# A change to a kernel

A Trainium2 kernel in Tile for eight cores. Each change is traced through the code before it is run; then its result is given, and at the end why.

## The inputs

From the reference program:

~~~python
D_MODEL = 1024
BATCH = 1
SEQ = 256
DEPTH = 1
HEAD_DIM = 64
N_HEADS = D_MODEL // HEAD_DIM
N_HEADS_MOBA = N_HEADS // 2
N_HEADS_DIL = N_HEADS - N_HEADS_MOBA
MOBA_BLOCK = 256
MOBA_TOPK = 3
Q_BLOCK = 128
DILATED_BRANCHES = ((128, 1), (512, 4), (2048, 16))
D_FF = ((8 * D_MODEL // 3 + 255) // 256) * 256
ROPE_THETA = 10000.0
RMS_EPS = 1e-6
NEG_INF = -1e30
ATTN_SCALE = 1.0 / math.sqrt(HEAD_DIM)
kernel_name = "hybrid_moba_dilated_parallel_heads"
_drawn_inputs = setup_float32
def setup_float32(seed: int = 0) -> dict:
    key = jax.random.key(0)
    ks = jax.random.split(key, 12)
    f32 = jnp.float32
    x = jax.random.normal(ks[0], (BATCH, SEQ, D_MODEL), f32)
    attn_norm = 1.0 + 0.02 * jax.random.normal(ks[1], (D_MODEL,), f32)
    w_in = jax.random.normal(ks[2], (D_MODEL, 3 * D_MODEL), f32) * D_MODEL ** -0.5
    moba_out_norm = 1.0 + 0.02 * jax.random.normal(ks[3], (N_HEADS_MOBA * HEAD_DIM,), f32)
    dil_out_norm = 1.0 + 0.02 * jax.random.normal(ks[4], (N_HEADS_DIL * HEAD_DIM,), f32)
    w_out = jax.random.normal(ks[5], (D_MODEL, D_MODEL), f32) * D_MODEL ** -0.5
    ffn_norm = 1.0 + 0.02 * jax.random.normal(ks[6], (D_MODEL,), f32)
    w_gate = jax.random.normal(ks[7], (D_MODEL, D_FF), f32) * D_MODEL ** -0.5
    w_up = jax.random.normal(ks[8], (D_MODEL, D_FF), f32) * D_MODEL ** -0.5
    w_down = jax.random.normal(ks[9], (D_FF, D_MODEL), f32) * D_FF ** -0.5
    final_norm = 1.0 + 0.02 * jax.random.normal(ks[10], (D_MODEL,), f32)
    return {"x": x, "attn_norm": attn_norm, "w_in": w_in,
            "moba_out_norm": moba_out_norm, "dil_out_norm": dil_out_norm,
            "w_out": w_out, "ffn_norm": ffn_norm, "w_gate": w_gate,
            "w_up": w_up, "w_down": w_down, "final_norm": final_norm}
def setup_float32(seed=0):
    import zlib
    import numpy as np
    out = dict(_drawn_inputs(seed))
    spreads = {}
    factors = {'moba_out_norm': 5.565, 'dil_out_norm': 5.325, 'ffn_norm': 4.907, 'final_norm': 2.935}
    for name, (base, spread) in spreads.items():
        noise = np.random.default_rng([zlib.crc32(name.encode()), seed]).standard_normal(out[name].shape)
        drawn = base * np.exp(spread * noise) if base else spread * noise
        out[name] = __import__('jax').numpy.asarray(drawn.astype(out[name].dtype))
    for name, factor in factors.items():
        out[name] = (out[name] * factor).astype(out[name].dtype)
    return out
def setup_inputs():
    return {k: jnp.asarray(v).astype(jnp.bfloat16) for k, v in setup_float32(0).items()}
~~~

## The kernel

This version passes the check below.

~~~python
import math
import numpy as np
import ml_dtypes
import concourse.bass as bass
import concourse.tile as tile
from concourse import mybir
BF = mybir.dt.bfloat16
F32 = mybir.dt.float32
ALU = mybir.AluOpType
ACTF = mybir.ActivationFunctionType
AX = mybir.AxisListType
ENG = mybir.EngineType
CORES = ("core_a", "core_b", "hbm")
EPS = 1e-6
def input_shard_spec():
    return {
        "w_out": (None, CORES),
        "w_gate": (None, CORES),
        "w_up": (None, CORES),
        "w_down": (CORES, None),
        "moba_out_norm": (("core_b", "hbm"),),
        "dil_out_norm": (("core_b", "hbm"),),
        "ffn_norm": (CORES,),
        "final_norm": (CORES,),
    }
def _rope_table():
    inv = (np.float32(10000.0) ** (-np.arange(0, 64, 2, dtype=np.float32) / np.float32(64))).astype(np.float32)
    ang = inv[:, None] * np.arange(256, dtype=np.float32)[None, :]
    cos, sin = np.cos(ang), np.sin(ang)
    c = np.concatenate([cos, cos, cos, cos], axis=0)
    s = np.concatenate([sin, -sin, sin, -sin], axis=0)
    t = np.stack([c, s], axis=1).reshape(128, 2, 2, 128).transpose(2, 0, 1, 3)
    return np.ascontiguousarray(t.reshape(2, 128, 256)).astype(ml_dtypes.bfloat16)
def _perms():
    ident = np.eye(128)
    e = np.arange(128)
    perm = np.zeros((128, 128))
    perm[e ^ 32, e] = 1.0
    return np.concatenate([ident, perm], axis=1).astype(ml_dtypes.bfloat16)
def _masks():
    q = np.arange(256)[:, None]
    k = np.arange(256)[None, :]
    rel = q - k
    causal = rel >= 0
    moba = np.where(causal, 0.0, -1e30)
    w = (causal & (rel <= 128)).astype(np.float64) + (causal & (rel % 4 == 0)) + (causal & (rel % 16 == 0))
    dil = np.where(w > 0, np.log(np.maximum(w, 1.0)), -1e30)
    both = []
    for i, m in enumerate((moba, dil)):
        m = m[128:]
        hi = m.astype(ml_dtypes.bfloat16)
        lo = np.where(m < -1.0, 0.0, m - hi.astype(np.float64)).astype(ml_dtypes.bfloat16)
        sel = np.zeros((128, 2))
        sel[:, i] = 1.0
        both.append(np.concatenate([hi, lo, sel.astype(ml_dtypes.bfloat16)], axis=1))
    return np.stack([both[0]] * 4 + [both[1]] * 4)
def kernel(tc, ins, outs):
    nc = tc.nc
    V, S, T, G = nc.vector, nc.scalar, nc.tensor, nc.gpsimd
    x, w_in = ins["x"], ins["w_in"]
    out = outs[0]
    rope_d = nc.inline_tensor(_rope_table(), name="rope_table")
    perm_d = nc.inline_tensor(_perms(), name="perm_table")
    mask_d = nc.inline_tensor(_masks(), name="mask_table")
    with tc.sbuf_pool(name="sb", bufs=1) as sb, tc.psum_pool(name="ps", bufs=8) as psp:
        def st(shape, dt, name):
            return sb.tile(shape, dt, name=name, tag=name)
        def pt(shape, dt, name):
            return psp.tile(shape, dt, name=name, tag="ps")
        allO = [st([128, 8, 128], BF, f"allO{b}") for b in range(2)]
        allS = [st([128, 8, 2], F32, f"allS{b}") for b in range(2)]
        allX = [st([128, 8, 128], BF, f"allX{b}") for b in range(2)]
        allXs = [st([128, 9, 1], F32, f"allXs{b}") for b in range(2)]
        allY = [st([128, 2, 8, 64], BF, f"allY{b}") for b in range(2)]
        allZ = [st([128, 2, 8, 64], BF, f"allZ{b}") for b in range(2)]
        allZs = [st([128, 9, 2], F32, f"allZs{b}") for b in range(2)]
        shared = [t[:] for t in allO + allX] + [t[:, :, 0:1] for t in allS] + [t[:, 0:8, :] for t in allXs + allZs]
        shared += [t[:, k] for t in allY + allZ for k in range(2)]
        with tc.manual_schedule(engines={ENG.PE, ENG.Activation, ENG.DVE, ENG.Pool, ENG.SP}), \
                tc.collective(replica_groups=[list(range(8))], shared_outs=shared, sems=18) as cc:
            cst = st([128, 2, 128], BF, "cst")
            pid = nc.sync.partition_id()
            x0 = st([128, 1024], BF, "x0")
            x1 = st([128, 1024], BF, "x1")
            xt = [x0, x1]
            S.dma_start(out=x0[:], in_=x[0, 0:128, :])
            avec = st([8, 128], BF, "avec")
            S.dma_start(out=avec[:], in_=ins["attn_norm"][:].rearrange("(c p) -> c p", p=128))
            S.dma_start(out=cst[:].rearrange("p a n -> p (a n)"), in_=perm_d[:, :])
            rope = [st([128, 2, 128], BF, f"rope{b}") for b in range(2)]
            ident, perm = cst[:, 0, :], cst[:, 1, :]
            zz = st([128, 128], BF, "zz")
            V.memset(zz[:], 0.0)
            def warm(n):
                dps = pt([128, 512], F32, "dps")
                for _ in range(n):
                    T.matmul(dps[:], lhsT=zz[:], rhs=zz[:].unsqueeze(1).to_broadcast([128, 4, 128]), start=True, stop=True)
            dmy = st([128, 1], F32, "dmy")
            S.activation(dmy[:], zz[:, 0:1], ACTF.Exp)
            ones = st([128, 128], BF, "ones")
            V.memset(ones[:], 1.0)
            nhalf = st([128, 2], F32, "nhalf")
            G.memset(nhalf[:], -0.5)
            permP = st([128, 2, 2, 128], BF, "permP")
            V.memset(permP[:], 0.0)
            vx = [st([128, 2, 192], BF, f"vx{b}") for b in range(2)]
            act = [st([128, 3, 128], BF, f"act{b}") for b in range(2)]
            wd = st([128, 3, 1024], BF, "wd")
            for b in range(2):
                G.memset(vx[b][:], 0.0)
                G.memset(act[b][:, 2, 96:128], 0.0)
                G.memset(allXs[b][:, 8:9, :], EPS)
                G.memset(allS[b][:, :, 1:2], EPS / 4)
                G.memset(allZs[b][:, 8:9, :], EPS / 2)
            win = st([128, 8, 3, 128], BF, "win")
            win_v = w_in[:, :].rearrange("(c p) (t n) -> p c t n", p=128, t=3)
            for c in range(0, 8, 4):
                for t in range(2):
                    nc.sync.dma_start(out=win[:, c:c + 4, t, :], in_=win_v[:, c:c + 4, t, bass.ds(pid * 128, 128)])
                if c == 0:
                    nc.sync.dma_start(out=rope[0][:].rearrange("p a n -> p (a n)"), in_=rope_d[0, :, :])
            nc.sync.dma_start(out=x1[:], in_=x[0, 128:256, :])
            mtab = st([128, 514], BF, "mtab")
            nc.sync.dma_start(out=mtab[:], in_=mask_d[bass.ds(pid, 1), :, :].rearrange("a p n -> p (a n)"))
            nc.sync.dma_start(out=win[:, :, 2, :], in_=win_v[:, :, 2, bass.ds(pid * 128, 128)])
            nc.sync.dma_start(out=rope[1][:].rearrange("p a n -> p (a n)"), in_=rope_d[1, :, :])
            ovec = st([3, 128], BF, "ovec")
            nc.sync.dma_start(out=ovec[0:1, :], in_=ins["moba_out_norm"][:].unsqueeze(0))
            nc.sync.dma_start(out=ovec[1:2, :], in_=ins["dil_out_norm"][:].unsqueeze(0))
            nc.sync.dma_start(out=ovec[2:3, :], in_=ins["ffn_norm"][:].unsqueeze(0))
            wout = st([128, 8, 128], BF, "wout")
            nc.sync.dma_start(out=wout[:], in_=ins["w_out"][:, :].rearrange("(c p) n -> p c n", p=128))
            xown = st([128, 2, 128], BF, "xown")
            nc.sync.dma_start(out=xown[:], in_=x[0, :, bass.ds(pid * 128, 128)].rearrange("(b p) n -> p b n", p=128))
            gfin = st([128, 128], BF, "gfin")
            wgu = st([128, 8, 2, 352], BF, "wgu")
            G.memset(wd[96:128, 2, :], 0.0)
            def load_gu(pieces):
                for c, t in pieces:
                    if True:
                        nm = ("w_gate", "w_up")[t]
                        nc.sync.dma_start(out=wgu[:, c:c + 2, t, :], in_=ins[nm][c * 128:(c + 2) * 128, :].rearrange("(c p) n -> p c n", p=128))
            def load_wd0():
                nc.sync.dma_start(out=wd[:, 0, :], in_=ins["w_down"][0:128, :])
            def load_wd1():
                nc.sync.dma_start(out=wd[:, 1, :], in_=ins["w_down"][128:256, :])
                nc.sync.dma_start(out=wd[0:96, 2, :], in_=ins["w_down"][256:352, :])
                nc.sync.dma_start(out=gfin[:], in_=ins["final_norm"][:].unsqueeze(0).to_broadcast([128, 128]))
            warm(6)
            gaps = pt([128, 8], BF, "gaps")
            T.transpose(gaps[:], avec[:], ident[0:8, 0:8])
            gA = st([128, 8], F32, "gA")
            V.tensor_copy(gA[:], gaps[:])
            kT = st([128, 256], BF, "kT")
            inc = {}
            def bc(k, dst, src, **kw):
                inc[k] = cc.remote_dma_broadcast_einops(dst, src, remote_sem=cc.sems[k], **kw)
            def wait(k, dst):
                cc.wait_inc(cc.sems[k], inc[k], acquire=[dst])
            AG = dict(repeat="R p f -> S p R f")
            gO = st([128, 1], F32, "gO")
            gF = st([128, 1], F32, "gF")
            def misc():
                ops = pt([128, 3], BF, "ops")
                T.transpose(ops[:], ovec[:], ident[0:3, 0:3])
                gt = st([128, 2], F32, "gt")
                yield "ops"
                V.tensor_tensor(gt[:], ops[:, 0:2], mtab[:, 512:514], ALU.mult)
                yield "gt"
                V.tensor_tensor(gO[:], gt[:, 0:1], gt[:, 1:2], ALU.add)
                yield "gO"
                V.tensor_copy(gF[:], ops[:, 2:3])
                yield "gF"
            x2b = [st([128, 128], BF, f"x2b{b}") for b in range(2)]
            x2l = [st([128, 128], BF, f"x2l{b}") for b in range(2)]
            def front(b):
                n = 128 * (b + 1)
                nd = 5 + b
                xpd = pt([128, nd, 128], BF, f"xpd{b}")
                xpa = pt([128, 8 - nd, 128], BF, f"xpa{b}")
                for c in range(8):
                    T.transpose(xpd[:, c, :] if c < nd else xpa[:, c - nd, :], xt[b][:, c * 128:(c + 1) * 128], ident)
                junk = st([128, 1024], BF, f"junk{b}")
                ss = [st([128, 1], F32, f"ssx{b}{i}") for i in range(2)]
                ce = st([128, 1], F32, f"ce{b}")
                r1 = st([128, 1], F32, f"r1{b}")
                xT = st([128, 8, 128], BF, f"xT{b}")
                hs = (512, 640)[b]
                def evd(lo, hi):
                    V.tensor_tensor(xT[:, lo:hi, :], xpd[:, lo:hi, :], gA[:, lo:hi].unsqueeze(2).to_broadcast([128, hi - lo, 128]), ALU.mult)
                def eva(c):
                    S.activation(xT[:, c, :], xpa[:, c - nd, :], ACTF.Identity, scale=gA[:, c:c + 1])
                def rpow():
                    V.scalar_tensor_tensor(ce[:], ss[0][:], EPS, ss[1][:], op0=ALU.add, op1=ALU.add)
                    G.tensor_tensor(r1[:], ce[:], nhalf[:, 0:1], ALU.pow)
                S.activation(junk[:, 0:hs], xt[b][:, 0:hs], ACTF.Square, scale=1.0 / 32, accum_out=ss[0][:])
                V.scalar_tensor_tensor(junk[:, hs:1024], xt[b][:, hs:1024], 1.0 / 1024, xt[b][:, hs:1024], op0=ALU.mult, op1=ALU.mult, accum_out=ss[1][:])
                yield "xt"
                if b == 0:
                    evd(0, 2)
                    rpow()
                    evd(2, nd)
                    for c in range(nd, 8):
                        eva(c)
                    for m in range(2):
                        for h in range(2):
                            V.tensor_copy(permP[:, m, h, h * 64:h * 64 + 64], cst[:, m, h * 64:h * 64 + 64])
                else:
                    evd(0, 3)
                    eva(6)
                    yield "xa"
                    rpow()
                    yield "r1"
                    evd(3, 6)
                    eva(7)
                yield "x"
                dr = st([128, 128], BF, f"dr{b}")
                cs = st([128, 2, 128], BF, f"cs{b}")
                qk = pt([128, 2, 128], F32, f"qk{b}") if b else None
                qkb = None if b else [pt([128, 128], F32, f"qk{b}{t}") for t in range(2)]
                rB = pt([128, 128], F32, f"rB{b}")
                def qkt(t):
                    return qk[:, t, :] if b else qkb[t][:]
                def rot():
                    T.matmul(rB[:], lhsT=ones[:], rhs=dr[:], start=True, stop=True)
                    V.tensor_tensor(cs[:], rB[:].unsqueeze(1).to_broadcast([128, 2, 128]), rope[b][:], ALU.mult)
                V.tensor_scalar(dr[:], ident, r1[:], None, op0=ALU.mult)
                if b == 1:
                    yield "dr"
                for i, (c4, t) in enumerate(((0, 0), (0, 1), (4, 0), (4, 1))):
                    if b == 1 and i > 0:
                        yield f"qk{i}"
                    for c in range(c4, c4 + 4):
                        T.matmul(qkt(t), lhsT=win[:, c, t, :], rhs=xT[:, c, :], start=(c == 0 and (i == 0 or b == 0)), stop=(c == 7 and (i == 3 or b == 0)))
                    if b == 0 and i == 1:
                        rot()
                    if b == 0 and i < 3:
                        warm(1)
                yield "qk"
                if b == 1:
                    rot()
                    yield "cs"
                u = st([128, 2, 128], BF, f"u{b}")
                w = st([128, 2, 128], BF, f"w{b}")
                if b == 0:
                    for t in range(2):
                        V.tensor_tensor(u[:, t, :], qkt(t), cs[:, 0, :], ALU.mult)
                        V.tensor_tensor(w[:, t, :], qkt(t), cs[:, 1, :], ALU.mult)
                else:
                    V.tensor_tensor(u[:], qk[:], cs[:, 0, :].unsqueeze(1).to_broadcast([128, 2, 128]), ALU.mult)
                    yield "u"
                    V.tensor_tensor(w[:], qk[:], cs[:, 1, :].unsqueeze(1).to_broadcast([128, 2, 128]), ALU.mult)
                yield "w"
                rpk = pt([128, 128], F32, f"rpk{b}")
                rpq = pt([128, 2, 128], F32, f"rpq{b}")
                for i, (uu, m) in enumerate(((u, 0), (w, 1))):
                    for h in range(2):
                        T.matmul(rpq[:, h, :], lhsT=permP[:, m, h, :], rhs=uu[:, 0, :], start=(i == 0 and h == 0), stop=(i == 1 and h == 1))
                    if b == 1:
                        T.matmul(rpk[:], lhsT=cst[:, m, :], rhs=uu[:, 1, :], start=(i == 0), stop=(i == 1))
                if b == 0:
                    for i, (uu, m) in enumerate(((u, 0), (w, 1))):
                        T.matmul(rpk[:], lhsT=cst[:, m, :], rhs=uu[:, 1, :], start=(i == 0), stop=(i == 1))
                yield "rp"
                qp = st([128, 2, 128], BF, f"qp{b}")
                S.activation(qp[:], rpq[:], ACTF.Identity, scale=0.125)
                V.tensor_copy(kT[:, b * 128:(b + 1) * 128], rpk[:])
                yield "rope"
                sp = [pt([128, n], F32, f"s{b}{h}") for h in range(2)]
                mo = 256 - n
                for h in range(2):
                    for i in range(2):
                        T.matmul(sp[h][:], lhsT=ident, rhs=mtab[:, i * 256 + mo:i * 256 + 256], start=(i == 0), stop=False)
                yield "mask"
                for h in range(2):
                    T.matmul(sp[h][:], lhsT=qp[:, h, :], rhs=kT[:, 0:n], start=False, stop=True)
                yield "Smm"
                negm = [st([128, 1], F32, f"negm{b}{h}") for h in range(2)]
                sm = [st([128, 1], F32, f"sm{b}{h}") for h in range(2)]
                P = [st([128, n], BF, f"P{b}{h}") for h in range(2)]
                for h in range(2):
                    V.tensor_reduce(negm[h][:], sp[h][:], axis=AX.X, op=ALU.max, negate=True)
                    S.activation(P[h][:], sp[h][:], ACTF.Exp, bias=negm[h][:], accum_out=sm[h][:])
                    yield f"n{h}"
                vp = pt([128, 128], F32, f"vp{b}")
                for c in range(8):
                    T.matmul(vp[:], lhsT=xT[:, c, :], rhs=win[:, c, 2, :], start=(c == 0), stop=(c == 7))
                S.activation(vx[b][:, :, 0:64], vp[:].rearrange("p (h e) -> p h e", h=2), ACTF.Identity, scale=r1[:])
                yield "vp"
                ri = [st([128, 1], F32, f"ri{b}{h}") for h in range(2)]
                Pn = [st([128, n], BF, f"Pn{b}{h}") for h in range(2)]
                PT = [st([128, b + 1, 128], BF, f"PT{b}{h}") for h in range(2)]
                for h in range(2):
                    V.reciprocal(ri[h][:], sm[h][:])
                    V.tensor_scalar(Pn[h][:], P[h][:], ri[h][:], None, op0=ALU.mult)
                    yield f"pn{h}"
                    ptp = pt([128, b + 1, 128], BF, f"ptp{b}{h}")
                    for kb in range(b + 1):
                        T.transpose(ptp[:, kb, :], Pn[h][:, kb * 128:(kb + 1) * 128], ident)
                    V.tensor_copy(PT[h][:], ptp[:])
                    yield f"pT{h}"
                op = pt([128, 2, 64], F32, f"o{b}")
                oT = pt([128, 128], F32, f"oT{b}")
                vf = [vx[kb][:].rearrange("p h e -> p (h e)") for kb in range(b + 1)]
                for h in range(2):
                    for kb in range(b + 1):
                        T.matmul(op[:, h, :], lhsT=PT[h][:, kb, :], rhs=vx[kb][:, h, 0:64], start=(h == 0 and kb == 0), stop=(h == 1 and kb == b))
                for h in range(2):
                    for kb in range(b + 1):
                        T.matmul(oT[:], lhsT=vf[kb][:, h * 128:h * 128 + 128], rhs=PT[h][:, kb, :], start=(h == 0 and kb == 0), stop=(h == 1 and kb == b))
                yield "PV"
                jo = st([128, 128], F32, f"jo{b}")
                sO = st([128, 1], F32, f"sO{b}")
                S.activation(jo[:], op[:].rearrange("p h e -> p (h e)"), ACTF.Square, scale=1.0 / math.sqrt(512.0), accum_out=sO[:])
                bc(2 + b, allS[b][:, :, 0:1], sO[:], **AG)
                OT = st([128, 128], BF, f"OT{b}")
                V.tensor_scalar(OT[:], oT[:], gO[:], None, op0=ALU.mult)
                bc(b, allO[b][:], OT[:], **AG)
                yield "OT"
            def wstage(b):
                wait(2 + b, allS[b][:, :, 0:1])
                ms = st([128, 2], F32, f"ms{b}")
                V.tensor_reduce(ms[:], allS[b][:].rearrange("p (g c) a -> p g (c a)", g=2), axis=AX.X, op=ALU.add)
                r = st([128, 2], F32, f"r2{b}")
                G.tensor_tensor(r[:], ms[:], nhalf[:], ALU.pow)
                yield "r"
                dgr = st([128, 2, 128], BF, f"dgr{b}")
                for g in range(2):
                    V.tensor_scalar(dgr[:, g, :], ident, r[:, g:g + 1], None, op0=ALU.mult)
                yield "dgr"
                wait(b, allO[b][:])
                wp = [pt([128, 128], F32, f"wp{b}{g}") for g in range(2)]
                for g in range(2):
                    for c in range(4):
                        T.matmul(wp[g][:], lhsT=allO[b][:, 4 * g + c, :], rhs=wout[:, 4 * g + c, :], start=(c == 0), stop=(c == 3))
                wps = st([128, 2, 128], BF, f"wps{b}")
                S.copy(wps[:, 0, :], wp[0][:])
                yield "wp"
                V.tensor_copy(wps[:, 1, :], wp[1][:])
                tp = pt([128, 128], F32, f"x2t{b}")
                T.matmul(tp[:], lhsT=xown[:, b, :], rhs=ident, start=True, stop=False)
                yield "wps"
                for g in range(2):
                    T.matmul(tp[:], lhsT=wps[:, g, :], rhs=dgr[:, g, :], start=False, stop=(g == 1))
                yield "x2T"
                payX = st([128, 128], BF, f"payX{b}")
                V.tensor_scalar(payX[:], tp[:], gF[:], None, op0=ALU.mult)
                bc(4 + b, allX[b][:], payX[:], **AG)
                j = st([128, 128], BF, f"jx2{b}")
                S.activation(j[:], tp[:], ACTF.Square, scale=1.0 / 32)
                yield "payX"
                xq = pt([128, 1], F32, f"xq{b}")
                T.matmul(xq[:], lhsT=j[:], rhs=ones[:, 0:1], start=True, stop=True)
                xs = st([128, 1], F32, f"xs{b}")
                V.tensor_copy(xs[:], xq[:])
                bc(12 + b, allXs[b][:, 0:8, :], xs[:], **AG)
                yield "xs"
                t1 = st([128, 128], F32, f"t1{b}")
                V.scalar_tensor_tensor(t1[:], wp[0][:], r[:, 0:1], xown[:, b, :], op0=ALU.mult, op1=ALU.add)
                yield "t1"
                x2f = st([128, 128], F32, f"x2f{b}")
                V.scalar_tensor_tensor(x2f[:], wp[1][:], r[:, 1:2], t1[:], op0=ALU.mult, op1=ALU.add)
                yield "x2f"
                V.tensor_copy(x2b[b][:], x2f[:])
                V.tensor_tensor(x2l[b][:], x2f[:], x2b[b][:], ALU.subtract)
                yield "x2l"
            CH = ((0, 128), (128, 256), (256, 352))
            rf = [st([128, 1], F32, f"rf{b}") for b in range(2)]
            gu = {}
            actT = [st([128, 3, 128], BF, f"actT{b}") for b in range(2)]
            def fstat(b):
                wait(4 + b, allX[b][:])
                wait(12 + b, allXs[b][:, 0:8, :])
                ms = st([128, 1], F32, f"mf{b}")
                V.tensor_reduce(ms[:], allXs[b][:, :, 0], axis=AX.X, op=ALU.add)
                G.tensor_tensor(rf[b][:], ms[:], nhalf[:, 0:1], ALU.pow)
            def xc(b, c):
                return allX[b][:, c, :]
            def guc(b, j, c0=0, c1=8):
                lo, hi = CH[j]
                if c0 == 0:
                    gu[b, j, "p"] = pt([128, 2, hi - lo], F32, f"gu{b}{j}")
                p = gu[b, j, "p"]
                for c in range(c0, c1):
                    T.matmul(p[:], lhsT=xc(b, c), rhs=wgu[:, c, :, lo:hi], start=(c == 0), stop=(c == 7))
                gu[b, j] = (p[:, 0, :], p[:, 1, :])
            def guall(b, c0, c1):
                if c0 == 0:
                    gu[b] = [pt([128, 352], F32, f"gu{b}{t}") for t in range(2)]
                ps = gu[b]
                for c in range(c0, c1):
                    for t in range(2):
                        T.matmul(ps[t][:], lhsT=xc(b, c), rhs=wgu[:, c, t, :], start=(c == 0), stop=(c == 7))
                for j, (lo, hi) in enumerate(CH):
                    gu[b, j] = (ps[0][:, lo:hi], ps[1][:, lo:hi])
            gst = {}
            def actA(b, j):
                lo, hi = CH[j]
                gst[b, j] = st([128, hi - lo], F32, f"gs{b}{j}")
                S.activation(gst[b, j][:], gu[b, j][0], ACTF.Silu, scale=rf[b][:])
            def actB(b, j):
                lo, hi = CH[j]
                V.tensor_tensor(act[b][:, j, 0:hi - lo], gst[b, j][:], gu[b, j][1], ALU.mult)
            def actc(b, j):
                actA(b, j)
                actB(b, j)
            def tr(b, j):
                ap = pt([128, 128], BF, f"at{b}{j}")
                T.transpose(ap[:], act[b][:, j, :], ident)
                if b == 1 and j > 0:
                    V.tensor_copy(actT[b][:, j, :], ap[:])
                else:
                    S.copy(actT[b][:, j, :], ap[:])
            yp = {}
            def down(b, j):
                for k in range(2):
                    for i in range(2):
                        if j == 0:
                            yp[b, k, i] = pt([128, 4, 64], F32, f"y{b}{k}{i}")
                        T.matmul(yp[b, k, i][:], lhsT=actT[b][:, j, :], rhs=wd[:, j, :].rearrange("p (i s k f) -> p k i s f", i=2, k=2, f=64)[:, k, i], start=(j == 0), stop=(j == 2))
            def ysend(b):
                for k in range(2):
                    if k == 1:
                        yield
                    ys = st([128, 8, 64], BF, f"ys{b}{k}")
                    V.tensor_scalar(ys[:, 0:4], yp[b, k, 0][:], rf[b][:], None, op0=ALU.mult)
                    S.activation(ys[:, 4:8], yp[b, k, 1][:], ACTF.Identity, scale=rf[b][:])
                    bc(6 + 2 * b + k, allY[b][:, k], ys[:].rearrange("p s f -> p (s f)"), rearrange="R p (S f) -> S p R f", sizes=dict(f=64))
            zp = {}
            zs = [st([128, 2], F32, f"zs{b}") for b in range(2)]
            def red0(b):
                for k in range(2):
                    zp[b, k] = pt([128, 64], F32, f"z{b}{k}")
                    for i, t in enumerate((x2b[b], x2l[b])):
                        T.matmul(zp[b, k][:], lhsT=ident, rhs=t[:, k * 64:k * 64 + 64], start=(i == 0), stop=False)
            def redmm(b, k):
                wait(6 + 2 * b + k, allY[b][:, k])
                for r in range(8):
                    T.matmul(zp[b, k][:], lhsT=ident, rhs=allY[b][:, k, r, :], start=False, stop=(r == 7))
            def redsq(b, k):
                j = st([128, 64], F32, f"jx3{b}{k}")
                S.activation(j[:], zp[b, k][:], ACTF.Square, scale=1.0 / 32, accum_out=zs[b][:, k:k + 1])
                if k == 1:
                    bc(16 + b, allZs[b][:, 0:8, :], zs[b][:], **AG)
            def redpay(b, k):
                payZ = st([128, 64], BF, f"payZ{b}{k}")
                V.tensor_tensor(payZ[:], zp[b, k][:], gfin[:, k * 64:k * 64 + 64], ALU.mult)
                bc((10, 14)[k] + b, allZ[b][:, k], payZ[:], **AG)
            ro = [st([128, 1], F32, f"ro{b}") for b in range(2)]
            def fina(b):
                wait(16 + b, allZs[b][:, 0:8, :])
                ms = st([128, 1], F32, f"mo{b}")
                V.tensor_reduce(ms[:], allZs[b][:].rearrange("p r k -> p (r k)"), axis=AX.X, op=ALU.add)
                rv = st([128, 1], F32, f"rv{b}")
                V.reciprocal(rv[:], ms[:])
                S.activation(ro[b][:], rv[:], ACTF.Sqrt)
            def finb(b):
                for k in range(2):
                    wait((10, 14)[k] + b, allZ[b][:, k])
                ot = st([128, 8, 2, 64], BF, f"ot{b}")
                for h in range(2):
                    V.tensor_scalar(ot[:, 4 * h:4 * h + 4], allZ[b][:, :, 4 * h:4 * h + 4, :].rearrange("p k r f -> p r k f"), ro[b][:], None, op0=ALU.mult)
                    if b == 1:
                        (nc.sync, S)[h].dma_start(out=out[0, b * 128:(b + 1) * 128, h * 512:(h + 1) * 512], in_=ot[:, 4 * h:4 * h + 4].rearrange("p r k f -> p (r k f)"))
                    elif h == 0:
                        fina(1)
                if b == 0:
                    nc.sync.dma_start(out=out[0, b * 128:(b + 1) * 128, :], in_=ot[:].rearrange("p r k f -> p (r k f)"))
            f0, f1 = front(0), front(1)
            def adv(f, name):
                got = next(f)
                assert got == name, (got, name)
            w0, w1, mi = wstage(0), wstage(1), misc()
            adv(f0, "xt")
            adv(f0, "x")
            warm(1)
            adv(f0, "qk")
            adv(f0, "w")
            adv(f0, "rp")
            adv(f0, "rope")
            adv(f1, "xt")
            adv(f0, "mask")
            adv(f0, "Smm")
            adv(f1, "xa")
            adv(f0, "n0")
            adv(f1, "r1")
            adv(f0, "n1")
            adv(f1, "x")
            adv(f0, "vp")
            adv(mi, "ops")
            adv(f0, "pn0")
            adv(f1, "dr")
            adv(f1, "qk1")
            adv(f1, "qk2")
            adv(mi, "gt")
            adv(f0, "pT0")
            adv(f1, "qk3")
            adv(f0, "pn1")
            adv(f0, "pT1")
            adv(f1, "qk")
            adv(f1, "cs")
            adv(mi, "gO")
            adv(mi, "gF")
            adv(f1, "u")
            adv(f0, "PV")
            load_gu([(0, 0), (0, 1), (2, 0)])
            adv(f0, "OT")
            V.memset(wgu[0:1, 2, 1, 0:1], 0.0)
            load_gu([(2, 1), (4, 0), (4, 1), (6, 0), (6, 1)])
            adv(f1, "w")
            adv(f1, "rp")
            adv(w0, "r")
            adv(f1, "rope")
            adv(f1, "mask")
            adv(f1, "Smm")
            adv(w0, "dgr")
            adv(w0, "wp")
            adv(f1, "n0")
            adv(w0, "wps")
            adv(f1, "n1")
            adv(f1, "vp")
            adv(w0, "x2T")
            adv(w0, "payX")
            adv(f1, "pn0")
            V.memset(wd[0:1, 0, 0:1], 0.0)
            load_wd0()
            adv(f1, "pT0")
            adv(w0, "xs")
            adv(f1, "pn1")
            adv(f1, "pT1")
            S.activation(dmy[:], zz[:, 0:1], ACTF.Silu)
            warm(1)
            adv(w0, "t1")
            adv(f1, "PV")
            adv(f1, "OT")
            V.memset(wd[0:1, 1, 0:1], 0.0)
            load_wd1()
            adv(w0, "x2f")
            fstat(0)
            guc(0, 0)
            adv(w1, "r")
            actc(0, 0)
            adv(w0, "x2l")
            adv(w1, "dgr")
            guc(0, 1)
            actA(0, 1)
            adv(w1, "wp")
            adv(w1, "wps")
            tr(0, 0)
            guc(0, 2, 0, 2)
            adv(w1, "x2T")
            guc(0, 2, 2, 8)
            adv(w1, "payX")
            adv(w1, "xs")
            actB(0, 1)
            actc(0, 2)
            tr(0, 1)
            down(0, 0)
            tr(0, 2)
            down(0, 1)
            down(0, 2)
            adv(w1, "t1")
            adv(w1, "x2f")
            adv(w1, "x2l")
            fstat(1)
            y0, y1 = ysend(0), ysend(1)
            next(y0)
            next(y0, None)
            guc(1, 0)
            actc(1, 0)
            red0(0)
            guc(1, 1)
            actc(1, 1)
            tr(1, 0)
            guc(1, 2)
            actA(1, 2)
            S.activation(dmy[:], zz[:, 0:1], ACTF.Sqrt)
            tr(1, 1)
            down(1, 0)
            actB(1, 2)
            tr(1, 2)
            down(1, 1)
            down(1, 2)
            next(y1)
            next(y1, None)
            for k in range(2):
                redmm(0, k)
                redpay(0, k)
                redsq(0, k)
            red0(1)
            redmm(1, 0)
            redpay(1, 0)
            redsq(1, 0)
            redmm(1, 1)
            redsq(1, 1)
            redpay(1, 1)
            fina(0)
            finb(0)
            finb(1)
~~~

## The check

Each version is built for the chip and then run in the instruction-level simulator with its race detector on. The run must end, and the outputs must be finite and agree with the reference within bounds. A version can fail by a data race, a semaphore race, a deadlock, NaN or inf, wrong values, a read of memory that it has not written, or a refusal by the build. The simulator fills memory that was never written with NaN and refuses most reads of bytes that still belong to an earlier tile. Tile gives a tile its slot at its first write; tiles of one tag take their slots in the order in which the code first writes them, while other ready work may be reordered; a deadlock over slots is found when the kernel is built.

## Change 1, to the kernel above

~~~diff
--- before.py
+++ after.py
@@ -176,16 +176,12 @@
             def front(b):
                 n = 128 * (b + 1)
                 nd = 5 + b
-                xpd = pt([128, nd, 128], BF, f"xpd{b}")
-                xpa = pt([128, 8 - nd, 128], BF, f"xpa{b}")
-                for c in range(8):
-                    T.transpose(xpd[:, c, :] if c < nd else xpa[:, c - nd, :], xt[b][:, c * 128:(c + 1) * 128], ident)
                 junk = st([128, 1024], BF, f"junk{b}")
                 ss = [st([128, 1], F32, f"ssx{b}{i}") for i in range(2)]
                 ce = st([128, 1], F32, f"ce{b}")
                 r1 = st([128, 1], F32, f"r1{b}")
                 xT = st([128, 8, 128], BF, f"xT{b}")
-                hs = (512, 640)[b]
+                hs = (512, 704)[b]
                 def evd(lo, hi):
                     V.tensor_tensor(xT[:, lo:hi, :], xpd[:, lo:hi, :], gA[:, lo:hi].unsqueeze(2).to_broadcast([128, hi - lo, 128]), ALU.mult)
                 def eva(c):
@@ -195,6 +191,11 @@
                     G.tensor_tensor(r1[:], ce[:], nhalf[:, 0:1], ALU.pow)
                 S.activation(junk[:, 0:hs], xt[b][:, 0:hs], ACTF.Square, scale=1.0 / 32, accum_out=ss[0][:])
                 V.scalar_tensor_tensor(junk[:, hs:1024], xt[b][:, hs:1024], 1.0 / 1024, xt[b][:, hs:1024], op0=ALU.mult, op1=ALU.mult, accum_out=ss[1][:])
+                yield "sq"
+                xpd = pt([128, nd, 128], BF, f"xpd{b}")
+                xpa = pt([128, 8 - nd, 128], BF, f"xpa{b}")
+                for c in range(8):
+                    T.transpose(xpd[:, c, :] if c < nd else xpa[:, c - nd, :], xt[b][:, c * 128:(c + 1) * 128], ident)
                 yield "xt"
                 if b == 0:
                     evd(0, 2)
@@ -222,14 +223,20 @@
                 def qkt(t):
                     return qk[:, t, :] if b else qkb[t][:]
                 def rot():
-                    T.matmul(rB[:], lhsT=ones[:], rhs=dr[:], start=True, stop=True)
+                    if b == 0:
+                        T.matmul(rB[:], lhsT=ones[:], rhs=dr[:], start=True, stop=True)
                     V.tensor_tensor(cs[:], rB[:].unsqueeze(1).to_broadcast([128, 2, 128]), rope[b][:], ALU.mult)
-                V.tensor_scalar(dr[:], ident, r1[:], None, op0=ALU.mult)
                 if b == 1:
+                    S.activation(dr[:], ident, ACTF.Identity, scale=r1[:])
                     yield "dr"
+                else:
+                    V.tensor_scalar(dr[:], ident, r1[:], None, op0=ALU.mult)
                 for i, (c4, t) in enumerate(((0, 0), (0, 1), (4, 0), (4, 1))):
                     if b == 1 and i > 0:
                         yield f"qk{i}"
+                        if i == 2:
+                            T.matmul(rB[:], lhsT=ones[:], rhs=dr[:], start=True, stop=True)
+                            yield "rB"
                     for c in range(c4, c4 + 4):
                         T.matmul(qkt(t), lhsT=win[:, c, t, :], rhs=xT[:, c, :], start=(c == 0 and (i == 0 or b == 0)), stop=(c == 7 and (i == 3 or b == 0)))
                     if b == 0 and i == 1:
@@ -264,6 +271,7 @@
                 yield "rp"
                 qp = st([128, 2, 128], BF, f"qp{b}")
                 S.activation(qp[:], rpq[:], ACTF.Identity, scale=0.125)
+                yield "qp"
                 V.tensor_copy(kT[:, b * 128:(b + 1) * 128], rpk[:])
                 yield "rope"
                 sp = [pt([128, n], F32, f"s{b}{h}") for h in range(2)]
@@ -292,11 +300,14 @@
                 PT = [st([128, b + 1, 128], BF, f"PT{b}{h}") for h in range(2)]
                 for h in range(2):
                     V.reciprocal(ri[h][:], sm[h][:])
+                    yield f"ri{h}"
                     V.tensor_scalar(Pn[h][:], P[h][:], ri[h][:], None, op0=ALU.mult)
                     yield f"pn{h}"
+                for h in range(2):
                     ptp = pt([128, b + 1, 128], BF, f"ptp{b}{h}")
                     for kb in range(b + 1):
                         T.transpose(ptp[:, kb, :], Pn[h][:, kb * 128:(kb + 1) * 128], ident)
+                    yield f"T{h}"
                     V.tensor_copy(PT[h][:], ptp[:])
                     yield f"pT{h}"
                 op = pt([128, 2, 64], F32, f"o{b}")
@@ -321,12 +332,13 @@
                 wait(2 + b, allS[b][:, :, 0:1])
                 ms = st([128, 2], F32, f"ms{b}")
                 V.tensor_reduce(ms[:], allS[b][:].rearrange("p (g c) a -> p g (c a)", g=2), axis=AX.X, op=ALU.add)
+                yield "ms"
                 r = st([128, 2], F32, f"r2{b}")
                 G.tensor_tensor(r[:], ms[:], nhalf[:], ALU.pow)
                 yield "r"
                 dgr = st([128, 2, 128], BF, f"dgr{b}")
                 for g in range(2):
-                    V.tensor_scalar(dgr[:, g, :], ident, r[:, g:g + 1], None, op0=ALU.mult)
+                    G.tensor_scalar(dgr[:, g, :], ident, r[:, g:g + 1], None, op0=ALU.mult)
                 yield "dgr"
                 wait(b, allO[b][:])
                 wp = [pt([128, 128], F32, f"wp{b}{g}") for g in range(2)]
@@ -346,9 +358,10 @@
                 payX = st([128, 128], BF, f"payX{b}")
                 V.tensor_scalar(payX[:], tp[:], gF[:], None, op0=ALU.mult)
                 bc(4 + b, allX[b][:], payX[:], **AG)
+                yield "payX"
                 j = st([128, 128], BF, f"jx2{b}")
                 S.activation(j[:], tp[:], ACTF.Square, scale=1.0 / 32)
-                yield "payX"
+                yield "jx"
                 xq = pt([128, 1], F32, f"xq{b}")
                 T.matmul(xq[:], lhsT=j[:], rhs=ones[:, 0:1], start=True, stop=True)
                 xs = st([128, 1], F32, f"xs{b}")
@@ -412,8 +425,8 @@
                 else:
                     S.copy(actT[b][:, j, :], ap[:])
             yp = {}
-            def down(b, j):
-                for k in range(2):
+            def down(b, j, ks=(0, 1)):
+                for k in ks:
                     for i in range(2):
                         if j == 0:
                             yp[b, k, i] = pt([128, 4, 64], F32, f"y{b}{k}{i}")
@@ -471,36 +484,44 @@
                 got = next(f)
                 assert got == name, (got, name)
             w0, w1, mi = wstage(0), wstage(1), misc()
+            adv(f0, "sq")
             adv(f0, "xt")
             adv(f0, "x")
             warm(1)
             adv(f0, "qk")
             adv(f0, "w")
             adv(f0, "rp")
+            adv(f0, "qp")
+            adv(f1, "sq")
             adv(f0, "rope")
             adv(f1, "xt")
             adv(f0, "mask")
             adv(f0, "Smm")
             adv(f1, "xa")
             adv(f0, "n0")
+            adv(f0, "n1")
             adv(f1, "r1")
-            adv(f0, "n1")
             adv(f1, "x")
             adv(f0, "vp")
             adv(mi, "ops")
-            adv(f0, "pn0")
+            adv(f0, "ri0")
             adv(f1, "dr")
             adv(f1, "qk1")
+            adv(f0, "pn0")
+            adv(f0, "ri1")
+            adv(mi, "gt")
+            adv(f0, "pn1")
+            adv(f0, "T0")
             adv(f1, "qk2")
-            adv(mi, "gt")
+            adv(f1, "rB")
             adv(f0, "pT0")
+            adv(f0, "T1")
+            adv(mi, "gO")
+            adv(mi, "gF")
+            adv(f0, "pT1")
             adv(f1, "qk3")
-            adv(f0, "pn1")
-            adv(f0, "pT1")
             adv(f1, "qk")
             adv(f1, "cs")
-            adv(mi, "gO")
-            adv(mi, "gF")
             adv(f1, "u")
             adv(f0, "PV")
             load_gu([(0, 0), (0, 1), (2, 0)])
@@ -509,55 +530,68 @@
             load_gu([(2, 1), (4, 0), (4, 1), (6, 0), (6, 1)])
             adv(f1, "w")
             adv(f1, "rp")
+            adv(f1, "qp")
+            adv(w0, "ms")
             adv(w0, "r")
+            adv(w0, "dgr")
             adv(f1, "rope")
             adv(f1, "mask")
             adv(f1, "Smm")
-            adv(w0, "dgr")
             adv(w0, "wp")
             adv(f1, "n0")
             adv(w0, "wps")
             adv(f1, "n1")
             adv(f1, "vp")
             adv(w0, "x2T")
+            adv(f1, "ri0")
             adv(w0, "payX")
+            adv(w0, "jx")
+            S.activation(dmy[:], zz[:, 0:1], ACTF.Silu)
             adv(f1, "pn0")
+            adv(f1, "ri1")
             V.memset(wd[0:1, 0, 0:1], 0.0)
             load_wd0()
+            adv(f1, "pn1")
+            warm(1)
+            adv(f1, "T0")
+            adv(w0, "xs")
+            warm(1)
             adv(f1, "pT0")
-            adv(w0, "xs")
-            adv(f1, "pn1")
+            adv(f1, "T1")
             adv(f1, "pT1")
-            S.activation(dmy[:], zz[:, 0:1], ACTF.Silu)
+            adv(w0, "t1")
             warm(1)
-            adv(w0, "t1")
+            guc(0, 0, 0, 2)
             adv(f1, "PV")
             adv(f1, "OT")
             V.memset(wd[0:1, 1, 0:1], 0.0)
             load_wd1()
+            guc(0, 0, 2, 8)
+            fstat(0)
             adv(w0, "x2f")
-            fstat(0)
-            guc(0, 0)
+            adv(w1, "ms")
             adv(w1, "r")
+            adv(w1, "dgr")
             actc(0, 0)
-            adv(w0, "x2l")
-            adv(w1, "dgr")
             guc(0, 1)
             actA(0, 1)
             adv(w1, "wp")
+            tr(0, 0)
+            guc(0, 2, 0, 4)
             adv(w1, "wps")
-            tr(0, 0)
-            guc(0, 2, 0, 2)
+            actB(0, 1)
             adv(w1, "x2T")
-            guc(0, 2, 2, 8)
+            guc(0, 2, 4, 8)
             adv(w1, "payX")
-            adv(w1, "xs")
-            actB(0, 1)
-            actc(0, 2)
+            adv(w1, "jx")
+            adv(w0, "x2l")
             tr(0, 1)
             down(0, 0)
+            actc(0, 2)
+            down(0, 1, (0,))
             tr(0, 2)
-            down(0, 1)
+            down(0, 1, (1,))
+            adv(w1, "xs")
             down(0, 2)
             adv(w1, "t1")
             adv(w1, "x2f")
~~~

### Trace

1. The diff, hunk by hunk.
 - `front`: the transposes into `xpd`/`xpa` move behind a new `"sq"` yield, and `hs` for b=1 goes from 640 to 704.
 - `rot`: for b=1 the `rB` matmul moves into the qk loop at i=2, and `dr1` is written by `S.activation`.
 - New yield `"qp"`.
 - The softmax loop is split: `ri`, `pn` for both heads, then `T`, `pT`.
 - `wstage`: yields `"ms"` and `"jx"`, and `dgr` is written on G.
 - `down` takes `ks`.
 - Driver: reordered; `guc(0, 0)` is cut into (0,2) and (2,8), with `fstat(0)` after both; `guc(0, 2)` is cut at 4; `down(0, 1)` is split by k; more `warm(1)`. The tag is "ps" with 8 banks; the semaphores involved are 4 and 12.

2. Do the generator names match the driver? f0: sq, xt, x, qk, w, rp, qp, rope, mask, Smm, n0, n1, vp, ri0, pn0, ri1, pn1, T0, pT0, T1, pT1, PV, OT. f1: sq, xt, xa, r1, x, dr, qk1, qk2, rB, qk3, qk, cs, u, w, rp, qp, and on as f0. w0 and w1: ms, r, dgr, wp, wps, x2T, payX, jx, xs, t1, x2f, x2l. `adv` asserts each one, and the order agrees.

3. `hs` = 704: S squares columns 0:704 and V covers 704:1024, so all 1024 columns enter `ss[0]` and `ss[1]` once. `junk1` is a private tile. Nothing is left uncovered.

4. Is `rB1` written before `rot` reads it? `adv(f1, "rB")` runs `T.matmul(rB[:], lhsT=ones[:], rhs=dr[:], ...)`, and `cs` comes five advances later. `dr1` is written at `"dr"`, before it. The bank is its own tile, so its start=True cannot clear the bits of the open group in `qk1`; two live tiles never share a bank.

5. Operands. `S.activation(dr[:], ident, ACTF.Identity, scale=r1[:])` takes a [128,1] scale, which the Trainium skill's ScalarE page allows. `G.tensor_scalar(dgr...)` reads `ident` and `r`, both SBUF, and writes SBUF, so the PSUM ban on that engine is not touched.

6. Split softmax: `Pn` and `PT` are per head and per b, so the longer lives overwrite nothing. `ri0` follows n0 and n1. `gO` is produced before `adv(f0, "OT")` reads it. `x2l0` is written before `red0(0)`.

7. PSUM slots. Early stretch, at `adv(f1, "rB")`: live are `ops`, `qk1`, `ptp00`, `rB1`, four. Middle, at `adv(f1, "PV")`: `wp01`, `gu00`, `o1`, `oT1`, four. Late: at the first `down(0, 0)` live are `wp10`, `wp11`, `gu02` and four y tiles, seven. `actc(0, 2)` then ends `gu02`, leaving six; `at02` makes seven and ends; `xq1` makes seven and ends. Eight is never exceeded, and every release needs only instructions earlier in the code. A strict rotation would give y010 the bank of `wp10`, still live, but the passing code has y001 in the same place (also with `wp10` live until after `down`), so strict rotation is not what is done. No slot cycle.

8. Split accumulations. `guc(0, 0, 0, 2)` allocates `gu00`, with start at c=0; `guc(0, 0, 2, 8)` fetches it as `gu[b, j, "p"]` and stops at c=7. `down(0, 1, (0,))` and `(1,)` accumulate to banks started in `down(0, 0)`; `actT` block 1 comes from `tr(0, 1)` before both. `wd` block 1 is loaded at `load_wd1()`. These are consistent.

9. Who writes the right-hand history of `guc`'s operand? `xc(b, c)` is `allX[b][:, c, :]`. Its writers are the eight cores' `bc(4 + b, allX[b][:], payX[:], **AG)`, remote DMAs that increment `cc.sems[4]` here. The only wait for them in the printed code is in `fstat`: `wait(4 + b, allX[b][:])`, which runs `cc.wait_inc(..., acquire=[dst])`.

10. Does that wait come before the first read? Before the change: `adv(w0, "x2f")`, `fstat(0)`, `guc(0, 0)`. After it: `adv(w0, "t1")`, `warm(1)`, `guc(0, 0, 0, 2)`, `adv(f1, "PV")`, `adv(f1, "OT")`, `load_wd1()`, `guc(0, 0, 2, 8)`, `fstat(0)`. So for b=0, j=0 the matmuls for c=0, c=1 (first), c=4 (middle) and c=7 (last) all read `allX0` ahead of the acquire.

11. Could something else order them? The PE instructions before c=0 wait on w0's and f1's local results: `xq0` from `jx`, `ptp11` from `Pn`, `zz` for warm. `wait(0, allO[0])` and `wait(2, allS[0])` show only that peers sent their attention shares, which precede their `payX`. Sem 12 is waited for in `fstat(0)` too, and `wait(5, allX[1])` comes still later. No local instruction holds PE until another core's `payX` has landed. The Trainium skill's DMA page says the ordering a kernel author has is the completion semaphore: data is known to have landed only once the full increment has arrived.

12. Could the matmuls be late enough in practice? From the send of `payX` to c=0 stand a few short V, S and PE operations, while the same page gives a DMA about 2 µs fixed cost; peers also drift. Timing does not order anything, so a late arrival is possible as well, and the slots of unarrived peers in `allX0` would hold fill. `guc(0, 1)` and `guc(0, 2)` follow `fstat(0)`, so they are covered; for b=1, `fstat(1)` still precedes `guc(1, 0)`.

13. Weighing. The certain fault is the unordered pair: remote write of `allX0` against the LDWEIGHTS/matmul reads of `gu00`, on every schedule. Reading unwritten NaN is a possible consequence that depends on timing. A refusal by the build for an unacquired read is not shown in the code. Slots, names and operands all close. The forecast is a data race on `allX0`.

Verdict before the run: it fails with a data race (chance of passing: 6 in 100).

### Result

The version failed with a data race.

~~~text
concourse.bass_interp.WorkerRaceCondition: Worker process crashed during simulation: 1 (exit code 1), 2 (exit code 1), 3 (exit code 1), 4 (exit code 1), 5 (exit code 1), 6 (exit code 1), 8 (exit code 1)
Worker 1 raised bass_rust.RaceCondition: Multi-core race on allX0_104: prior op issued by core 0, current op issued by core 0 (detected on core 0)
READ(allX0_104) without proper synchronization with prior op WRITE(allX0_104) that updates collective_4_88 to 2, but this READ only waited on collective_4_88 >= 0.
Prior Instruction I-478 :  PL RemoteDMABroadcastHostgenTriggerAnt wait:S[DVE_88]>=46 out=[dt.bfloat16@allX0_104_set:[[1024, 128], [1, 1024]]] in=[dt.bfloat16@payX0_476_set:[[128, 128], [1, 128]]] contiguous_bytes=256 remote_sem=105 remote_sem_name=collective_4_88 local_sem_update=SyncUpdate(sync_type='semaphore', id=134, ant_name='DMAHOSTGEN3_88', update_mode='sem-add-imm', update_value=16, update_reg=None) src_stride_d=0 src_stride_i=262144 src_stride_j=0 dst_stride_s=256 dst_stride_i=262144 dst_stride_j=0 dim_i=128 dim_j=1 dst_shared=False cce=0 cce_dtype=0 replica_group_size=8 port_peer_onl [cut]
Current Instruction I-1168 :  PE Ldweights wait:S[DMAHOSTGEN3_88]>=16 in=[dt.bfloat16@allX0_104_set:[[1024, 128], [1, 128]]] tile_size=(128, 128) tile_position=(0, 0)  layer=timed_kernel
Prior Instruction Traceback:
File "kernel.py", line 547, in kernel
adv(w0, "payX")
File "kernel.py", line 484, in adv
got = next(f)
File "kernel.py", line 360, in wstage
bc(4 + b, allX[b][:], payX[:], **AG)
File "kernel.py", line 157, in bc
inc[k] = cc.remote_dma_broadcast_einops(dst, src, remote_sem=cc.sems[k], **kw)
~~~

## Trying a fix

Steps 9 to 11 found it: I-478 raises `collective_4_88` to 2, while the `Ldweights` I-1168 on `allX0_104` requires only 0. The declaration for slot 4 must precede `guc(0, 0, 0, 2)`. Placing it in `guc`, once per b, keeps the early matmuls and the late `fstat(0)`.

~~~diff
--- before.py
+++ after.py
@@ -383,5 +383,4 @@
             actT = [st([128, 3, 128], BF, f"actT{b}") for b in range(2)]
             def fstat(b):
-                wait(4 + b, allX[b][:])
                 wait(12 + b, allXs[b][:, 0:8, :])
                 ms = st([128, 1], F32, f"mf{b}")
@@ -393,4 +392,6 @@
                 lo, hi = CH[j]
                 if c0 == 0:
+                    if j == 0:
+                        wait(4 + b, allX[b][:])
                     gu[b, j, "p"] = pt([128, 2, hi - lo], F32, f"gu{b}{j}")
                 p = gu[b, j, "p"]
~~~

Every read of `allX` now follows its one declaration, for b=0 and for b=1, and each of slots 4 and 5 is still announced once. TensorE may now wait for peers before `o1`, but each peer sends `payX0` without needing that product, so no cycle closes. The bank count stays as traced, at most seven. The remaining risk is a fault hidden behind the race, for instance in the `dgr` write moved to Pool. Chance of passing: 88 in 100.

The patched version passed the check.

The run confirms that no race on `allX` remains and that no hidden fault showed, in the simulator; the patched version was not run on a chip. The patch cures the fault and adds no order beyond what the reads need. None of the eight matmuls of `guc(0, 0)` now runs ahead of the peers' shares. The change had let all eight of them do so, c=0 and c=1 in the first piece and c=2 to c=7 in the second. `guall` also reads `xc` without a wait, but the printed driver never calls it.

## Why change 1 failed

The rule is a settled fact: `cc.wait_inc` by default executes nothing, and of this core's accesses of the acquired buffer only the later ones wait for the count. In the passing kernel `fstat(0)` stood before `guc(0, 0)`, and that order protected the reads.

A chip would be open to harm too (not run): nothing in the printed code holds PE until the peers' shares land, so stale shares could enter `gu00`.

The trace in hindsight. The forecast of a data race was right. Steps 9 to 11 decided it and hold.

Step 4 is false in "`cs` comes five advances later". After `adv(f1, "rB")` come pT0, T1, gO, gF, pT1, qk3, qk, then cs: the eighth advance. The matmul still precedes the read.

The result settles step 13's doubt about the build: the version built and ran to a detector report. It does not show NaN. The pass of the patched version fits the closings in steps 2 to 8. Step 7's view on strict rotation rests on inference about slots.

To carry over. When a change moves, splits or adds an access of a buffer filled by a remote broadcast, or moves the `wait_inc` that acquires it, check that this `wait_inc` stands in code order before the first access that needs the arrived data, since of this core's accesses of that buffer it orders only the later ones.
